# A change to a kernel

A Trainium2 kernel in raw Bass. Each change is traced through the code before it is run; then its result is given, and at the end why.

## The inputs

From the reference program:

~~~python
D_MODEL = 1024
BATCH = 1
SEQ = 128
DEPTH = 2
DEC_BATCH = 1
DEC_SEQ = 128
PAST_LEN = 128
GRID_W = 64
N_MIXERS = 2
N_ATTN_LAYERS = (DEPTH + N_MIXERS - 1) // N_MIXERS
N_CONV_LAYERS = DEPTH // N_MIXERS
N_HEADS = 8
HEAD_DIM = 64
V_DIM = 2 * HEAD_DIM
ROPE_THETA = 10000.0
Q_BLOCK = 128
CONV_WIDTH = 31
N_EXPERTS = 16
N_GROUPS = 4
EXPERTS_PER_GROUP = N_EXPERTS // N_GROUPS
TOP_K = 2
D_EXPERT = 512
EPS = 1e-6
kernel_name = 'hybrid_diffattn_conformer_moe_prefix_dit_step'
_drawn_inputs = setup_inputs
def setup_inputs(seed: int = 0) -> dict:
    key = jax.random.key(seed)
    ks = list(jax.random.split(key, 40))
    def nrm(i, shape, scale):
        return jax.random.normal(ks[i], shape, jnp.float32) * scale
    D = D_MODEL
    return {
        'x_prompt': nrm(0, (BATCH, SEQ, D), 1.0),
        'x_sample': nrm(1, (DEC_BATCH, DEC_SEQ, D), 1.0),
        'cache_k': nrm(2, (DEC_BATCH, N_ATTN_LAYERS, PAST_LEN, N_HEADS, 2 * HEAD_DIM), 1.0),
        'cache_v': nrm(3, (DEC_BATCH, N_ATTN_LAYERS, PAST_LEN, N_HEADS, V_DIM), 1.0),
        'c': nrm(4, (DEC_BATCH, D), 1.0),
        'c_ctx': nrm(5, (D,), 1.0),
        'norm1_g': 1.0 + nrm(6, (DEPTH, D), 0.02),
        'norm2_g': 1.0 + nrm(7, (DEPTH, D), 0.02),
        'ada_w': nrm(8, (DEPTH, D, 6 * D), 0.5 * D ** -0.5),
        'ada_b': nrm(9, (DEPTH, 6 * D), 0.01),
        'attn_w_qkv': nrm(10, (N_ATTN_LAYERS, D, 3 * D), D ** -0.5),
        'attn_w_o': nrm(11, (N_ATTN_LAYERS, D, D), D ** -0.5),
        'attn_lambda_q1': nrm(12, (N_ATTN_LAYERS, HEAD_DIM), 0.1),
        'attn_lambda_k1': nrm(13, (N_ATTN_LAYERS, HEAD_DIM), 0.1),
        'attn_lambda_q2': nrm(14, (N_ATTN_LAYERS, HEAD_DIM), 0.1),
        'attn_lambda_k2': nrm(15, (N_ATTN_LAYERS, HEAD_DIM), 0.1),
        'attn_subln_g': 1.0 + nrm(16, (N_ATTN_LAYERS, V_DIM), 0.02),
        'conv_w_pw1': nrm(17, (N_CONV_LAYERS, D, 2 * D), D ** -0.5),
        'conv_b_pw1': nrm(18, (N_CONV_LAYERS, 2 * D), 0.01),
        'conv_w_dw': nrm(19, (N_CONV_LAYERS, CONV_WIDTH, D), CONV_WIDTH ** -0.5),
        'conv_b_dw': nrm(20, (N_CONV_LAYERS, D), 0.01),
        'conv_ln_g': 1.0 + nrm(21, (N_CONV_LAYERS, D), 0.02),
        'conv_ln_b': nrm(22, (N_CONV_LAYERS, D), 0.01),
        'conv_w_pw2': nrm(23, (N_CONV_LAYERS, D, D), D ** -0.5),
        'conv_b_pw2': nrm(24, (N_CONV_LAYERS, D), 0.01),
        'router_w': nrm(25, (D, N_EXPERTS), D ** -0.5),
        'router_bias': nrm(26, (N_EXPERTS,), 0.01),
        'moe_w_gate': nrm(27, (DEPTH, N_EXPERTS, D, D_EXPERT), D ** -0.5),
        'moe_w_up': nrm(28, (DEPTH, N_EXPERTS, D, D_EXPERT), D ** -0.5),
        'moe_w_down': nrm(29, (DEPTH, N_EXPERTS, D_EXPERT, D), D_EXPERT ** -0.5),
        'final_norm_g': 1.0 + nrm(30, (D,), 0.02),
    }
def setup_inputs(seed=0):
    import zlib
    import numpy as np
    out = dict(_drawn_inputs(seed))
    spreads = {}
    factors = {'norm1_g': 2.8,
     'attn_lambda_q2': 8.396,
     'attn_subln_g': 3.379,
     'conv_b_pw1': 18.183,
     'conv_b_dw': 11.588,
     'conv_ln_g': 10.573,
     'conv_ln_b': 30.456,
     'conv_b_pw2': 8.0,
     'final_norm_g': 7.506,
     'cache_k': 8.0,
     'cache_v': 8.0}
    for name, (base, spread) in spreads.items():
        noise = np.random.default_rng([zlib.crc32(name.encode()), seed]).standard_normal(out[name].shape)
        drawn = base * np.exp(spread * noise) if base else spread * noise
        out[name] = jnp.asarray(drawn.astype(out[name].dtype))
    for name, factor in factors.items():
        out[name] = (out[name] * factor).astype(out[name].dtype)
    return out
~~~

## The kernel

This version passes the check below. Parts that the changes do not touch are left out, as marked.

~~~python
from contextlib import ExitStack
import numpy as np
import concourse.bass as bass
from concourse import mybir
F32 = mybir.dt.float32
F32R = mybir.dt.float32r
I32 = mybir.dt.int32
ALU = mybir.AluOpType
ACT = mybir.ActivationFunctionType
AX = mybir.AxisListType.X
P = 128
D = 1024
DC = D // P
T = 128
HT = T // 2
NH = 8
HD = 64
NE = 16
# ... lines 19 to 21 left out
KW = 31
PAD = KW // 2
# ... lines 24 to 28 left out
FAR = 4096.0
# ... lines 30 to 50 stand in the diff
R_ADA = [0, 12]
R_G1 = [24, 26]
R_G2 = [28, 30]
# ... lines 54 to 56 left out
V_BPW1, V_BDW, V_LNG, V_LNB, V_SUB, V_ALL = 0, 16, 24, 32, 40, 41
def constants():
# ... lines 59 to 69 left out
    cols = np.tile(np.arange(grid_w, dtype=np.float32), T // grid_w)
# ... lines 71 to 82 left out
    return 6 * e - 2 + (half if e == NE else 2 * kind + half)
# ... lines 84 to 90 stand in the diff
    return sum(b < n for b in SPLIT)
# ... lines 92 to 95 left out
def trunk_kernel(nc, a, y_prompt, y_sample, new_k, new_v):
    ctx = ExitStack()
    with ctx:
        base = 16512
        place = [base]
        def at(name, off, shape, dt=F32):
            return nc.alloc_sbuf_tensor_at(name, shape, dt, offset=off)
# ... lines 103 to 108 left out
        ring = sb("ring", [P, RING, 4, 512])
# ... lines 110 to 115 left out
        mod = at("mod", mod_at, [P, 6, D])
        hT_at = take(8192)
        hT = at("hT", hT_at, [P, DC, 2, T])
# ... lines 119 to 124 stand in the diff
        yl = at("yl", mod_at + 4096, [P, 2, 512], F32R)
# ... lines 126 to 142 left out
        probsT = at("probsT", split_at + 12288, [P, 2, 2, P])
# ... lines 144 to 146 left out
        u_pad = at("u_pad", split_at, [P, DC, 2, T + 2 * PAD])
        conv = at("conv", split_at + 10112, [P, DC, 2, T])
# ... lines 149 to 167 left out
        chan = sb("chan", [P, V_ALL])
        wdw = sb("wdw", [P, DC, KW])
        cond = sb("cond", [P, 2, DC])
        silu_c = sb("silu_c", [P, 2, DC])
        lam_in = at("lam_in", mod_at + 20480, [P, 4, HD])
        lam = sb("lam", [P, 8])
        stat = sb("stat", [P, 72])
# ... lines 175 to 184 left out
        bank = [ctx.enter_context(nc.psum_tensor(f"bank{i}", [P, 512], F32)) for i in range(8)]
        ACC, G, U, DN, X = bank[0:4], bank[4], bank[5], bank[6], bank[7]
        def sem(name):
            return ctx.enter_context(nc.semaphore(name))
        landed = [sem(f"landed{i}") for i in range(RING)]
        pe_used = sem("pe_used")
        hi_done, lo_done = sem("hi_done"), sem("lo_done")
        in_first, in_x, in_vec = sem("in_first"), sem("in_x"), sem("in_vec")
        in_cache_k, in_cache_v, in_wdw = sem("in_cache_k"), sem("in_cache_v"), sem("in_wdw")
        out_kv, out_y = sem("out_kv"), sem("out_y")
        act_chain, dve_chain = sem("act_chain"), sem("dve_chain")
# ... lines 196 to 201 stand in the diff
        hT_mm, hT_act, hT_dve = sem("hT_mm"), sem("hT_act"), sem("hT_dve")
        x_mix, x_add, x_moe = sem("x_mix"), sem("x_add"), sem("x_moe")
        qkv_c, qkv_l, roped = sem("qkv_c"), sem("qkv_l"), sem("roped")
        qk_mm, qkT_act, qkT_dve = sem("qk_mm"), sem("qkT_act"), sem("qkT_dve")
        scores_mm, max_done, exp_done = sem("scores_mm"), sem("max_done"), sem("exp_done")
        combined, pT_mm, pT_evac = sem("combined"), sem("pT_mm"), sem("pT_evac")
        pv_mm, o_evac, o_normed, oT_mm, oT_evac = (sem("pv_mm"), sem("o_evac"), sem("o_normed"),
                                                   sem("oT_mm"), sem("oT_evac"))
        sub_ms, sub_rms = sem("sub_ms"), sem("sub_rms")
        wdw_mm, wdw_ready, sig_done, u_done = sem("wdw_mm"), sem("wdw_ready"), sem("sig_done"), sem("u_done")
        pads_zero, conv_dve = sem("pads_zero"), sem("conv_dve")
# ... lines 213 to 226 left out
        def wait_block(eng, n, i=None):
            v = 16 * (n // RING + 1)
            eng.wait_ge(landed[n % RING], v if i is None else i * 16 + v)
        def high(sc, n, i=None):
            k = split_index(n)
            wait_block(sc, n, i)
            if k >= HI:
                sc.wait_ge(pe_used, lin(i, RING, SPLIT[k - HI] + 1))
            sc.activation(w_hi[:, k % HI, :, :], ring[:, n % RING, :, :], ACT.Copy).then_inc(hi_done, 1)
        def low(ve, n, i=None):
            k = split_index(n)
            ve.wait_ge(hi_done, lin(i, SPLITS, k + 1))
            ve.tensor_tensor(w_lo[n % RING][:, :, :], ring[:, n % RING, :, :], w_hi[:, k % HI, :, :],
                             ALU.subtract).then_inc(lo_done, 1)
        def lin(i, per_i, const):
            return const if i is None else i * per_i + const
        def ada_block(layer, n):
            src = a["ada_w"][layer].rearrange("(p c) n -> p c n", c=DC)
            g, hf = n // 2, n % 2
            return src[:, 4 * hf:4 * hf + 4, g * 512:(g + 1) * 512]
        def qkv_block(n):
            src = a["attn_w_qkv"][0].rearrange("(p c) n -> p c n", c=DC)
            g, hf = n // 2, n % 2
            return src[:, 4 * hf:4 * hf + 4, g * 512:(g + 1) * 512]
        def wo_block(n):
            src = a["attn_w_o"][0].rearrange("(c p) n -> p c n", p=P)
            g, hf = n // 2, n % 2
            return src[:, 4 * hf:4 * hf + 4, g * 512:(g + 1) * 512]
        PW1_ORDER = [0, 2, 1, 3]
        def pw1_block(n):
            src = a["conv_w_pw1"][0].rearrange("(p c) n -> p c n", c=DC)
            g, hf = PW1_ORDER[n // 2], n % 2
            return src[:, 4 * hf:4 * hf + 4, g * 512:(g + 1) * 512]
        def pw2_block(n):
            src = a["conv_w_pw2"][0].rearrange("(c p) n -> p c n", p=P)
            g, hf = n // 2, n % 2
            return src[:, 4 * hf:4 * hf + 4, g * 512:(g + 1) * 512]
# ... lines 264 to 273 left out
        def evac_transposed(copy, ni, t, q):
            src = bank[2 * t + q][:, :]
            if ni % 2:
                return copy(hTm[:, 4 * q:4 * q + 4, t, :], src.rearrange("p (c i) -> p c i", c=4))
            return copy(hT[:, 4 * q:4 * q + 4, :, t * HT:(t + 1) * HT],
                        src.rearrange("p (c g i) -> p c g i", c=4, g=2))
        def qk_target(m):
            what, g, q = QK_ITEMS[m]
            return (ckT[:, 4 * q:4 * q + 4, :] if what == 2
                    else (qT, kT)[what][:, 4 * q:4 * q + 4, g, :])
# ... lines 284 to 308 left out
        def _(sp):
            def load(n, src, i=None):
                sp.dma_start(ring[:, n % RING, :, :], src).then_inc(landed[n % RING], 16)
            def free(n, i=None):
                if n >= 0:
                    sp.wait_ge(pe_used, lin(i, RING, n + 1))
            def moe_stream(layer):
                def expert_step(e0, i=None):
                    e = lin(i, 2, e0)
                    for what in ("G0", "G1", "D0", "D1", "U0", "U1"):
                        if (what[0] == "D" and e0 == 0) or (what[0] != "D" and e0 == NE):
                            continue
                        n = BASE_MOE[layer] + expert_place(e0, what)
                        free(n - RING, i)
                        load(n, expert_block(layer, e - 1 if what[0] == "D" else e, what))
                expert_step(0)
                expert_step(1)
                with sp.Fori(0, 6) as i:
                    expert_step(2, i)
                    expert_step(3, i)
                for e0 in range(14, NE + 1):
                    expert_step(e0)
            def overflow(layer):
                sp.wait_ge(routed, 3 * layer + 3)
                n_over = sp.value_load(flag[0:1, 0:1], min_val=0, max_val=1)
                with sp.If(n_over > 0):
                    o = over[layer]
                    for r in range(OVER):
                        with sp.Fori(0, NE) as e:
                            sp.wait_ge(o["dve"], e * OV_DVE + (r * NE * OV_DVE + 1))
                            for j, what in enumerate(("G0", "G1", "U0", "U1", "D0", "D1")):
# ... lines 340 to 370 stand in the diff
                sp.dma_start(mixed(y_sample[0], t, 1), h[HT:P, t, :]).then_inc(out_y, 16)
# ... lines 372 to 374 left out
        def _(pe):
            def row_bcast(out, r, stop):
                return pe.matmul(out, ident[0:R_ALL, r:r + 1].broadcast_to([R_ALL, P]), rows[:, :],
                                 start=True, stop=stop)
            def adaln(layer):
                pe.wait_ge(condT_ready, 4 * layer + 4)
                if layer:
# ... lines 382 to 390 stand in the diff
                                mm = pe.matmul(bank[n % 2][:, :], condT[:, 4 * hf + k, :, :], w[:, k, :],
                                               start=(hf == 0 and k == 0 and part == 0),
# ... lines 393 to 415 stand in the diff
                    for q in range(2):
# ... lines 417 to 423 left out
            def qkv_proj():
                for n in range(6):
                    if n >= 2:
# ... lines 427 to 433 stand in the diff
                                c = 4 * hf + k
                                mm = pe.matmul(bank[4 + 2 * (n % 2) + g][:, :], hT[:, c, g, :],
                                               ring[:, b % RING, k, :], start=(c == 0), stop=(c == DC - 1))
                        mm.then_inc(pe_used, 1)
# ... lines 438 to 455 left out
            def scores(un):
                hd, g = un // 2, un % 2
# ... lines 458 to 464 stand in the diff
                    mm = pe.matmul(out[:, g * P:(g + 1) * P], q, kT[HD * m:HD * m + HD, hd, g, :],
                                   start=True, stop=True)
                mm.then_inc(scores_mm, 1)
            def probs_transpose(un):
# ... lines 469 to 472 left out
                for kc in range(g + 1):
                    mm = pe.transpose(bank[un % 2][:, kc * P:(kc + 1) * P],
                                      probs[:, un % 2, kc * P:(kc + 1) * P], ident)
                mm.then_inc(pT_mm, 1)
            def pv(un):
                hd, g = un // 2, un % 2
                pe.wait_ge(pT_evac, un + 1)
                if un >= 2:
                    pe.wait_ge(o_evac, un - 1)
                for kc in range(g + 1):
                    val = (cache_v_sb[:, hd * P:(hd + 1) * P] if kc < g
                           else qkv[:, g, 2 * D + hd * P:2 * D + (hd + 1) * P])
                    mm = pe.matmul(bank[2 + un % 2][:, 0:P], probsT[:, un % 2, kc, :], val,
                                   start=(kc == 0), stop=(kc == g))
                mm.then_inc(pv_mm, 1)
            def attention():
                qkv_proj()
                qk_transposes()
# ... lines 491 to 502 stand in the diff
                            hd = 4 * q + k
                            mm = pe.transpose(bank[2 * g + q][:, k * P:(k + 1) * P],
# ... lines 505 to 513 stand in the diff
                                c = 4 * hf + k
                                mm = pe.matmul(bank[4 + 2 * n + t][:, :], oT[:, c, t, :],
                                               ring[:, b % RING, k, :], start=(c == 0), stop=(c == DC - 1))
                        mm.then_inc(pe_used, 1)
            def convolution():
                pe.wait_ge(in_wdw, 16)
                for c in range(DC):
# ... lines 521 to 527 stand in the diff
                    wait_block(pe, b + 1)
                    if n == 3:
                        pe.wait_ge(wdw_ready, 1)
                    for k in range(4):
                        for c in range(DC):
                            mm = pe.matmul(bank[2 * n + k // 2][:, (k % 2) * 256:(k % 2) * 256 + 256],
                                           ring[:, (b + c // 4) % RING, c % 4, k * P:(k + 1) * P],
# ... lines 535 to 541 stand in the diff
                pe.wait_ge(squared, 1)
                for c in range(DC):
# ... lines 544 to 555 stand in the diff
                                c = 4 * hf + k
                                mm = pe.matmul(bank[4 + 2 * n + t][:, :], conv_act[:, c, t, :, :],
                                               ring[:, b % RING, k, :], start=False, stop=(c == DC - 1))
                        mm.then_inc(pe_used, 1)
# ... lines 560 to 573 left out
            def experts(layer):
                eo, b0 = NE * layer, BASE_MOE[layer]
# ... lines 576 to 713 left out
# ... lines 714 to 721 stand in the diff
# ... lines 722 to 734 left out
        def _(sc):
            def square_sums(ni):
# ... lines 737 to 740 left out
                sc.activation(stat[:, 4:6], stat[:, 2:4], ACT.Sqrt).then_inc(rms_ready, 1)
            def evac_hT(ni):
                for q in range(2):
                    sc.wait_ge(hT_mm, 4 * ni + q + 1)
                    evac_transposed(lambda o, i_: sc.activation(o, i_, ACT.Copy), ni, 0, q).then_inc(hT_act, 1)
            def adaln(layer):
# ... lines 747 to 777 stand in the diff
# ... lines 778 to 780 left out
                    sc.activation(qk_target(m), bank[m % 4][:, :], ACT.Copy).then_inc(qkT_act, 1)
                for un in range(2 * NH + 2):
                    if un < 2 * NH:
# ... lines 784 to 788 left out
                        else:
# ... lines 790 to 800 stand in the diff
# ... lines 801 to 803 left out
                        sc.activation(probsT[:, v % 2, 0:v % 2 + 1, :], bank[v % 2][:, 0:w],
                                      ACT.Copy).then_inc(pT_evac, 1)
                    if un >= 2:
                        v = un - 2
                        sc.wait_ge(pv_mm, v + 1)
                        sc.activation(h[:, v % 2, (v // 2) * P:(v // 2 + 1) * P], bank[2 + v % 2][:, 0:P],
                                      ACT.Copy).then_inc(o_evac, 1)
                sc.wait_ge(sub_ms, 1)
                sc.activation(stat[:, 32:48], stat[:, 16:32], ACT.Sqrt).then_inc(sub_rms, 1)
                for m in range(4):
                    g, q = m // 2, m % 2
                    sc.wait_ge(oT_mm, m + 1)
                    sc.activation(oT[:, 4 * q:4 * q + 4, :, g * HT:(g + 1) * HT],
                                  bank[m][:, :].rearrange("p (c t i) -> p c t i", c=4, t=2),
                                  ACT.Copy, scale=chan[:, V_SUB:V_SUB + 1]).then_inc(oT_evac, 1)
# ... lines 819 to 830 stand in the diff
                sc.activation(rstd_c[:, :], mean[:, :], ACT.Sqrt).then_inc(std_ready, 1)
                sc.wait_ge(scaled, 1)
                for c in range(DC):
                    sc.activation(conv_act[:, c, :, :, :].rearrange("p t g i -> p g t i"),
                                  conv[:, c, :, :].rearrange("p g (t i) -> p g t i", t=2),
                                  ACT.Silu, bias=chan[:, V_LNB + c:V_LNB + c + 1],
                                  scale=chan[:, V_LNG + c:V_LNG + c + 1]).then_inc(conv_silu, 1)
            def experts(layer):
                eo, b0 = NE * layer, BASE_MOE[layer]
# ... lines 840 to 909 left out
            def overflow(layer):
                o = over[layer]
                n_over = sc.value_load(flag[0:1, 0:1], min_val=0, max_val=1)
                with sc.If(n_over > 0):
                    for r in range(OVER):
                        with sc.Fori(0, NE) as e:
                            sc.wait_ge(o["pe"], e * OV_PE + (r * NE * OV_PE + 2))
                            sc.activation(over_g[0:SLOTS, 0, :], G[0:SLOTS, :], ACT.Silu).then_inc(o["act"], 1)
            for dst, src in SMALL:
                sc.dma_start(dst, src).then_inc(in_vec, 16)
            for t in range(2):
                sc.dma_start(x[0:HT, t, :], mixed(xp, t, 0)).then_inc(in_x, 16)
                sc.dma_start(x[HT:P, t, :], mixed(xl, t, 1)).then_inc(in_x, 16)
            sc.dma_start(cache_v_sb[:, :], a["cache_v"][0, 0].rearrange("t h e -> t (h e)")).then_inc(in_cache_v, 16)
            sc.wait_ge(in_first, IN_FIRST)
            sc.activation(silu_c[:, :, :], cond[:, :, :], ACT.Silu).then_inc(cond_silu, 1)
            sc.wait_ge(lam_sums, 2)
            sc.activation(lam[:, 2:4], lam[:, 0:2], ACT.Exp).then_inc(lam_exp, 1)
# ... lines 928 to 937 stand in the diff
# ... lines 938 to 950 left out
# ... lines 951 to 974 stand in the diff
        def _(ve):
            chain = [0]
            def link(ins):
                chain[0] += 1
                ins.then_inc(dve_chain, 1)
                ve.wait_ge(dve_chain, chain[0])
            def adaln(layer):
# ... lines 982 to 985 left out
                for g in range(2):
# ... lines 987 to 989 left out
# ... lines 990 to 1012 stand in the diff
                ve.wait_ge(rms_ready, ni + 1)
                link(ve.reciprocal(stat[:, 6:8], stat[:, 4:6]))
# ... lines 1015 to 1021 stand in the diff
                    ve.tensor_tensor(h[:, t, :], h[:, t, :], mod[:, 3 * w, :], ALU.add).then_inc(h_ready, 1)
# ... lines 1023 to 1025 left out
            def add_gated(layer, gate):
                for n in range(2):
                    ve.wait_ge(pe_used, BASE_MOE[layer] - 2 + 2 * n)
                    for t in range(2):
                        cols = slice(n * 512, (n + 1) * 512)
                        link(ve.tensor_tensor(h[:, t, cols], bank[4 + 2 * n + t][:, :], mod[:, gate, cols], ALU.mult))
                        ve.tensor_tensor(x[:, t, cols], x[:, t, cols], h[:, t, cols], ALU.add).then_inc(x_mix, 1)
# ... lines 1033 to 1039 stand in the diff
                x1, x2 = qk[:, :, :, 0, :], qk[:, :, :, 1, :]
                cos, sin = (cst[:, c0:c0 + 32].rearrange("p (a f) -> p a f", a=2).unsqueeze(1)
# ... lines 1042 to 1055 left out
                for un in range(2 * NH + 1):
                    if un < 2 * NH:
# ... lines 1058 to 1067 stand in the diff
                        v = un - 1
# ... lines 1069 to 1080 left out
                ve.wait_ge(o_evac, 2 * NH)
                link(ve.tensor_tensor(o_sq[:, :, :], h[:, :, :], h[:, :, :], ALU.mult))
                link(ve.reduce_sum(stat[:, 16:32], o_sq[:, :, :].rearrange("p g (n e) -> p (g n) e", n=NH), AX))
                ve.tensor_scalar(stat[:, 16:32], stat[:, 16:32], 1.0 / P, EPS, ALU.mult, ALU.add).then_inc(sub_ms, 1)
                ve.wait_ge(sub_rms, 1)
                link(ve.reciprocal(stat[:, 56:72], stat[:, 32:48]))
# ... lines 1087 to 1092 stand in the diff
                  .then_inc(wdw_ready, 1)
                ve.wait_ge(pads_zero, 2)
                for cc in range(DC):
                    q, k = cc // 4, cc % 4
                    ve.wait_ge(sig_done, cc + 1)
                    ve.scalar_tensor_tensor(out=u_pad[:, cc, :, PAD:PAD + T],
                                            in0=bank[4 * q + k // 2][:, (k % 2) * 256:(k % 2) * 256 + 256]
                                            .rearrange("p (g i) -> p g i", g=2),
# ... lines 1101 to 1108 stand in the diff
                ve.tensor_tensor(all_c, all_c, mean[:, :].unsqueeze(1).broadcast_to([P, DC, 2 * T]),
# ... lines 1110 to 1114 left out
                ve.wait_ge(std_ready, 1)
# ... lines 1116 to 1121 stand in the diff
                link(ve.tensor_tensor(scratch, v, top.unsqueeze(2).broadcast_to(shape), ALU.is_equal))
                link(ve.tensor_tensor(scratch, scratch, prio.unsqueeze(1).broadcast_to(shape), ALU.mult))
# ... lines 1124 to 1352 left out
~~~

## The check

Each version is built for the chip and then run in the instruction-level simulator with its race detector on. The run must end, and the outputs must be finite and agree with the reference within bounds. A version can fail by a data race, a semaphore race, a deadlock, NaN or inf, wrong values, a read of memory that it has not written, or a refusal by the build. The simulator fills memory that was never written with NaN and refuses most reads of bytes that still belong to an earlier tile.

## Change 1, to the kernel above

~~~diff
--- before.py
+++ after.py
@@ -30,21 +30,25 @@
 BIG = 1e30
 RING = 12
 HI = 5
-ADA_BLOCKS = 24
+ADA_BLOCKS = 12
 QKV_BLOCKS = 12
 WO_BLOCKS = 4
 PW1_BLOCKS = 8
 PW2_BLOCKS = 4
 MOE_BLOCKS = 96
-MIX0_BLOCKS = ADA_BLOCKS + QKV_BLOCKS + WO_BLOCKS
-MIX1_BLOCKS = ADA_BLOCKS + PW1_BLOCKS + PW2_BLOCKS
-BASE_MIX = [0, MIX0_BLOCKS + MOE_BLOCKS]
-BASE_MOE = [MIX0_BLOCKS, MIX0_BLOCKS + MOE_BLOCKS + MIX1_BLOCKS]
+MIX0_BLOCKS = ADA_BLOCKS + QKV_BLOCKS + ADA_BLOCKS + WO_BLOCKS
+MIX1_BLOCKS = ADA_BLOCKS + PW1_BLOCKS + ADA_BLOCKS + PW2_BLOCKS
+BASE_ADA1 = [0, MIX0_BLOCKS + MOE_BLOCKS]
+BASE_PROJ = [BASE_ADA1[k] + ADA_BLOCKS for k in range(2)]
+BASE_ADA2 = [BASE_PROJ[0] + QKV_BLOCKS, BASE_PROJ[1] + PW1_BLOCKS]
+BASE_OUT = [BASE_ADA2[k] + ADA_BLOCKS for k in range(2)]
+BASE_MOE = [BASE_OUT[0] + WO_BLOCKS, BASE_OUT[1] + PW2_BLOCKS]
+ADA2_BANK = [6, 2]
+ADA2_STEP = 3
 C_ID, C_ONE, C_TRI, C_SLOT, C_COS, C_SIN, C_PR4, C_PR16 = 0, 128, 256, 384, 512, 544, 576, 580
 C_OVER = 596
 C_FOLD = C_OVER + 64
 C_ALL = C_FOLD + P
-CONV_DVE = DC
 OV_DVE, OV_PE = 18, 5
 QK_ITEMS = [(2, 0, 0), (2, 0, 1), (1, 0, 0), (1, 0, 1), (0, 0, 0), (0, 0, 1),
             (0, 1, 0), (0, 1, 1), (1, 1, 0), (1, 1, 1)]
@@ -84,7 +88,7 @@
 NATIVE = "U1"
 NOT_SPLIT = {BASE_MOE[k] + expert_place(e, NATIVE) for k in range(2) for e in range(NE)}
 for k in range(2):
-    NOT_SPLIT |= set(range(BASE_MIX[k] + ADA_BLOCKS, BASE_MOE[k]))
+    NOT_SPLIT |= set(range(BASE_PROJ[k], BASE_MOE[k]))
 SPLIT = [n for n in range(BASE_MOE[1] + MOE_BLOCKS) if n not in NOT_SPLIT]
 SPLITS = 10
 def split_index(n):
@@ -119,6 +123,7 @@
         hTm = at("hTm", hT_at, [P, DC, 2, P])
         moe_tmp = at("moe_tmp", hT_at, [P, 4, 512])
         condT = at("condT", hT_at, [P, DC, 4, 32], F32R)
+        condM = at("condM", hT_at, [P, DC, 2, HT])
         ada_part = at("ada_part", hT_at + 4096, [P, 2, 512])
         xs = at("xs", hT_at, [P, 2, DC, P], F32R)
         yh = at("yh", mod_at, [P, 2, 512], F32R)
@@ -196,6 +201,8 @@
         cond_silu, condT_ready = sem("cond_silu"), sem("condT_ready")
         ada_mm, part_evac, ada_evac = sem("ada_mm"), sem("part_evac"), sem("ada_evac")
         ada_gmm, ada_gcopy = sem("ada_gmm"), sem("ada_gcopy")
+        ada2_evac, scale2_done = sem("ada2_evac"), sem("scale2_done")
+        condM_ready = sem("condM_ready")
         chan_mm, chan_ready = sem("chan_mm"), sem("chan_ready")
         lam_sums, lam_exp = sem("lam_sums"), sem("lam_exp")
         ssq, ms_ready, rms_ready, h_ready = sem("ssq"), sem("ms_ready"), sem("rms_ready"), sem("h_ready")
@@ -340,31 +347,22 @@
                                 sp.dma_start(over_w[:, j, :, :], expert_block(layer, e, what)).then_inc(o["w"], 16)
             for dst, src in FIRST:
                 sp.dma_start(dst, src).then_inc(in_first, 16)
-            for n in range(ADA_BLOCKS):
-                free(n - RING)
-                load(n, ada_block(0, n))
-            for n in range(QKV_BLOCKS):
-                free(ADA_BLOCKS + n - RING)
-                load(ADA_BLOCKS + n, qkv_block(n))
-            for n in range(WO_BLOCKS):
-                free(ADA_BLOCKS + QKV_BLOCKS + n - RING)
-                load(ADA_BLOCKS + QKV_BLOCKS + n, wo_block(n))
-            moe_stream(0)
-            overflow(0)
-            b = BASE_MIX[1]
-            for n in range(ADA_BLOCKS):
-                free(b + n - RING)
-                load(b + n, ada_block(1, n))
-            b += ADA_BLOCKS
-            for n in range(PW1_BLOCKS):
-                free(b + n - RING)
-                load(b + n, pw1_block(n))
-            b += PW1_BLOCKS
-            for n in range(PW2_BLOCKS):
-                free(b + n - RING)
-                load(b + n, pw2_block(n))
-            moe_stream(1)
-            overflow(1)
+            for layer, proj, n_proj, out, n_out in ((0, qkv_block, QKV_BLOCKS, wo_block, WO_BLOCKS),
+                                                    (1, pw1_block, PW1_BLOCKS, pw2_block, PW2_BLOCKS)):
+                for n in range(ADA_BLOCKS):
+                    free(BASE_ADA1[layer] + n - RING)
+                    load(BASE_ADA1[layer] + n, ada_block(layer, n))
+                for n in range(n_proj):
+                    free(BASE_PROJ[layer] + n - RING)
+                    load(BASE_PROJ[layer] + n, proj(n))
+                for n in range(ADA_BLOCKS):
+                    free(BASE_ADA2[layer] + n - RING)
+                    load(BASE_ADA2[layer] + n, ada_block(layer, ADA_BLOCKS + n))
+                for n in range(n_out):
+                    free(BASE_OUT[layer] + n - RING)
+                    load(BASE_OUT[layer] + n, out(n))
+                moe_stream(layer)
+                overflow(layer)
             sp.wait_ge(h_ready, 10)
             for t in range(2):
                 sp.dma_start(mixed(y_prompt[0], t, 0), h[0:HT, t, :]).then_inc(out_y, 16)
@@ -382,9 +380,9 @@
                     pe.wait_ge(x_moe, layer)
                 def products(n):
                     if n >= 2:
-                        pe.wait_ge(part_evac, 12 * layer + n - 1)
+                        pe.wait_ge(part_evac, 6 * layer + n - 1)
                     for hf in range(2):
-                        b = BASE_MIX[layer] + 2 * n + hf
+                        b = BASE_ADA1[layer] + 2 * n + hf
                         pe.wait_ge(lo_done, split_index(b) + 1)
                         for k in range(4):
                             for part, w in enumerate((w_hi[:, split_index(b) % HI], w_lo[b % RING][:, :, :])):
@@ -393,23 +391,39 @@
                                                stop=(hf == 1 and k == 3 and part == 1))
                         mm.then_inc(pe_used, 1)
                 def fold(n):
-                    pe.wait_ge(part_evac, 12 * layer + n + 1)
+                    pe.wait_ge(part_evac, 6 * layer + n + 1)
                     if n >= 4:
-                        pe.wait_ge(ada_evac, 12 * layer + n - 3)
+                        pe.wait_ge(ada_evac, 6 * layer + n - 3)
                     row_bcast(bank[2 + n % 4][:, :], R_ADA[layer] + n, False)
                     pe.matmul(bank[2 + n % 4][:, :], cst[:, C_FOLD:C_FOLD + P], ada_part[:, n % 2, :],
                               start=False, stop=True).then_inc(ada_mm, 1)
-                    i, j = n // 6, n % 6
-                    if j in (2, 3):
-                        if i or layer:
-                            pe.wait_ge(ada_evac, 12 * layer + 6 * i + j - 6 + 1)
-                        row_bcast(bank[4 + j][:, :], (R_G2 if i else R_G1)[layer] + j - 2, True)\
-                            .then_inc(ada_gmm, 1)
-                for n in range(13):
-                    if n < 12:
+                    if n in (2, 3):
+                        row_bcast(bank[4 + n][:, :], R_G1[layer] + n - 2, True).then_inc(ada_gmm, 1)
+                for n in range(7):
+                    if n < 6:
                         products(n)
                     if n:
                         fold(n - 1)
+            def ada2_chunk(layer, c):
+                n, k = c // DC, c % DC
+                b = BASE_ADA2[layer] + c // 4
+                out = bank[ADA2_BANK[layer] + n % 2][:, :]
+                if k == 0:
+                    if n == 0:
+                        pe.wait_ge(condM_ready, layer + 1)
+                    if n >= 2:
+                        pe.wait_ge(ada2_evac, 6 * layer + n - 1)
+                    row_bcast(out, R_ADA[layer] + 6 + n, False)
+                if k % 4 == 0:
+                    wait_block(pe, b)
+                mm = pe.matmul(out, condM[:, k, :, :], ring[:, b % RING, k % 4, :],
+                               start=False, stop=(k == DC - 1))
+                if k % 4 == 3:
+                    mm.then_inc(pe_used, 1)
+            def ada2_weights(layer):
+                pe.wait_ge(ada2_evac, 6 * layer + 6)
+                for q in range(2):
+                    row_bcast(bank[2 + q][:, :], R_G2[layer] + q, True).then_inc(ada_gmm, 1)
             def transpose_h(ni):
                 for t in range(2):
                     pe.wait_ge(h_ready, 2 * ni + t + 1)
@@ -427,7 +441,7 @@
                         pe.wait_ge(qkv_c, n - 1)
                         pe.wait_ge(qkv_l, n - 1)
                     for hf in range(2):
-                        b = ADA_BLOCKS + 2 * n + hf
+                        b = BASE_PROJ[0] + 2 * n + hf
                         wait_block(pe, b)
                         for k in range(4):
                             for g in range(2):
@@ -458,7 +472,7 @@
                 if un >= 2:
                     pe.wait_ge(exp_done, 2 * (un - 1))
                 for m in range(2):
-                    out = bank[4 + 2 * (un % 2) + m]
+                    out = bank[4 + un % 2][:, 256 * m:256 * (m + 1)]
                     q = qT[HD * m:HD * m + HD, hd, g, :]
                     if g == 1:
                         pe.matmul(out[:, 0:P], q, ckT[HD * m:HD * m + HD, hd, :], start=True, stop=True)
@@ -491,12 +505,15 @@
                 for un in range(2 * NH + 2):
                     if un < 2 * NH:
                         scores(un)
+                        for c in range(ADA2_STEP * un, ADA2_STEP * (un + 1)):
+                            ada2_chunk(0, c)
                     if 1 <= un <= 2 * NH:
                         probs_transpose(un - 1)
                     if un >= 2:
                         pv(un - 2)
                 pe.wait_ge(o_normed, 1)
                 pe.wait_ge(pT_evac, 2 * NH)
+                pe.wait_ge(ada2_evac, 6)
                 for g in range(2):
                     for q in range(2):
                         for k in range(4):
@@ -505,9 +522,10 @@
                                               h[:, g, hd * P:(hd + 1) * P], ident)
                         mm.then_inc(oT_mm, 1)
                 pe.wait_ge(oT_evac, 4)
+                ada2_weights(0)
                 for n in range(2):
                     for hf in range(2):
-                        b = ADA_BLOCKS + QKV_BLOCKS + 2 * n + hf
+                        b = BASE_OUT[0] + 2 * n + hf
                         wait_block(pe, b)
                         for k in range(4):
                             for t in range(2):
@@ -521,7 +539,7 @@
                     mm = pe.transpose(X[:, c * KW:(c + 1) * KW], wdw_rows[:, c * P:(c + 1) * P],
                                       ident[0:KW, 0:KW])
                 mm.then_inc(wdw_mm, 1)
-                b0 = BASE_MIX[1] + ADA_BLOCKS
+                b0 = BASE_PROJ[1]
                 for n in range(4):
                     b = b0 + 2 * n
                     wait_block(pe, b)
@@ -535,7 +553,10 @@
                                            hT[:, c, :, :], start=(c == 0), stop=(c == DC - 1))
                             if k == 3 and c % 4 == 3:
                                 mm.then_inc(pe_used, 1)
-                pe.wait_ge(conv_dve, CONV_DVE * KW)
+                pe.wait_ge(sig_done, 4)
+                for c in range(6 * DC):
+                    ada2_chunk(1, c)
+                pe.wait_ge(conv_dve, DC * KW)
                 for c in range(DC):
                     mm = pe.matmul(bank[0][:, 0:256], ones, conv[:, c, :, :], start=(c == 0), stop=(c == DC - 1))
                 mm.then_inc(sum_mm, 1)
@@ -544,12 +565,13 @@
                     mm = pe.matmul(bank[1][:, 0:256], ones, conv_sq[:, c, :, :], start=(c == 0),
                                    stop=(c == DC - 1))
                 mm.then_inc(var_mm, 1)
+                ada2_weights(1)
                 pe.wait_ge(conv_silu, DC)
                 for n in range(2):
                     for t in range(2):
                         row_bcast(bank[4 + 2 * n + t][:, :], R_PW2 + n, False)
                     for hf in range(2):
-                        b = b0 + PW1_BLOCKS + 2 * n + hf
+                        b = BASE_OUT[1] + 2 * n + hf
                         wait_block(pe, b)
                         for k in range(4):
                             for t in range(2):
@@ -714,8 +736,8 @@
             pe.wait_ge(chan_ready, 2)
             for layer in range(2):
                 adaln(layer)
-                pe.wait_ge(ada_evac, 12 * layer + 12)
-                pe.wait_ge(ada_gcopy, 4 * layer + 4)
+                pe.wait_ge(ada_evac, 6 * layer + 6)
+                pe.wait_ge(ada_gcopy, 2 * layer + 2)
                 transpose_h(2 * layer)
                 if layer == 0:
                     attention()
@@ -747,31 +769,38 @@
                 if layer:
                     sc.wait_ge(x_moe, layer)
                 def part(n):
-                    sc.wait_ge(pe_used, BASE_MIX[layer] + 2 * n + 2)
+                    sc.wait_ge(pe_used, BASE_ADA1[layer] + 2 * n + 2)
                     if n >= 2:
-                        sc.wait_ge(ada_mm, 12 * layer + n - 1)
+                        sc.wait_ge(ada_mm, 6 * layer + n - 1)
                     sc.activation(ada_part[:, n % 2, :], bank[n % 2][:, :], ACT.Copy).then_inc(part_evac, 1)
                 def weights(n):
-                    i, j = n // 6, n % 6
-                    if j in (2, 3):
-                        q = j - 2
-                        sc.wait_ge(ada_gmm, 4 * layer + 2 * i + q + 1)
-                        sc.activation(mod[:, 3 * i + 1, q * 512:(q + 1) * 512], bank[6 + q][:, :],
+                    if n in (2, 3):
+                        sc.wait_ge(ada_gmm, 4 * layer + n - 1)
+                        sc.activation(mod[:, 1, (n - 2) * 512:(n - 1) * 512], bank[4 + n][:, :],
                                       ACT.Copy).then_inc(ada_gcopy, 1)
-                for n in range(14):
-                    if n < 12:
-                        high(sc, BASE_MIX[layer] + 2 * n)
-                        high(sc, BASE_MIX[layer] + 2 * n + 1)
-                    if 1 <= n < 13:
+                for n in range(8):
+                    if n < 6:
+                        high(sc, BASE_ADA1[layer] + 2 * n)
+                        high(sc, BASE_ADA1[layer] + 2 * n + 1)
+                    if 1 <= n < 7:
                         part(n - 1)
                     if n >= 2:
                         weights(n - 2)
+            def ada2_cond(layer):
+                sc.wait_ge(pe_used, BASE_ADA2[layer])
+                sc.activation(condM[:, :, :, :], silu_c[:, :, :].rearrange("p g c -> p c g").unsqueeze(3)
+                              .broadcast_to([P, DC, 2, HT]), ACT.Copy).then_inc(condM_ready, 1)
+            def ada2_copy(layer, n):
+                sc.wait_ge(pe_used, BASE_ADA2[layer] + 2 * n + 2)
+                sc.activation(mod[:, 3 + n // 2, (n % 2) * 512:(n % 2) * 512 + 512],
+                              bank[ADA2_BANK[layer] + n % 2][:, :], ACT.Copy).then_inc(ada2_evac, 1)
             def attention():
                 for n in range(6):
-                    sc.wait_ge(pe_used, ADA_BLOCKS + 2 * n + 2)
+                    sc.wait_ge(pe_used, BASE_PROJ[0] + 2 * n + 2)
                     sc.activation(qkv[:, 0, n * 512:(n + 1) * 512], bank[4 + 2 * (n % 2)][:, :],
                                   ACT.Copy).then_inc(qkv_c, 1)
                 sc.wait_ge(qkv_c, 6)
+                ada2_cond(0)
                 sc.dma_start(new_k, qkv[:, 0, D:2 * D]).then_inc(out_kv, 16)
                 sc.dma_start(new_v, qkv[:, 0, 2 * D:3 * D]).then_inc(out_kv, 16)
                 for m in range(0, len(QK_ITEMS), 2):
@@ -790,11 +819,14 @@
                             sc.wait_ge(qk_mm, len(QK_ITEMS))
                         for m in range(2):
                             sc.activation(probs[:, un % 2, m * 256:m * 256 + w],
-                                          bank[4 + 2 * (un % 2) + m][:, 0:w], ACT.Exp,
+                                          bank[4 + un % 2][:, 256 * m:256 * m + w], ACT.Exp,
                                           bias=stat[:, 8 + 2 * (un % 2) + m:9 + 2 * (un % 2) + m],
                                           scale=HD ** -0.5,
                                           accum_out=stat[:, 12 + 2 * (un % 2) + m:13 + 2 * (un % 2) + m])\
                               .then_inc(exp_done, 1)
+                    for n in range(6):
+                        if (DC * n + DC - 1) // ADA2_STEP == un - 1:
+                            ada2_copy(0, n)
                     if 1 <= un <= 2 * NH:
                         v = un - 1
                         w = (v % 2 + 1) * P
@@ -819,12 +851,15 @@
             def convolution():
                 for cc in range(DC):
                     q, k = cc // 4, cc % 4
-                    sc.wait_ge(pe_used, BASE_MIX[1] + ADA_BLOCKS + 4 * q + 4)
+                    sc.wait_ge(pe_used, BASE_PROJ[1] + 4 * q + 4)
                     if cc >= 2:
                         sc.wait_ge(u_done, cc - 1)
                     sc.activation(sig[:, cc % 2, :], bank[4 * q + 2 + k // 2][:, (k % 2) * 256:(k % 2) * 256 + 256],
                                   ACT.Sigmoid, bias=chan[:, V_BPW1 + DC + cc:V_BPW1 + DC + cc + 1])\
                       .then_inc(sig_done, 1)
+                ada2_cond(1)
+                for n in range(6):
+                    ada2_copy(1, n)
                 sc.wait_ge(centred, 1)
                 sc.activation(conv_sq[:, :, :, :], conv[:, :, :, :], ACT.Square).then_inc(squared, 1)
                 sc.wait_ge(var_ready, 1)
@@ -928,10 +963,10 @@
             for layer in range(2):
                 adaln(layer)
                 if layer:
-                    sc.wait_ge(pe_used, BASE_MIX[1] + ADA_BLOCKS)
+                    sc.wait_ge(pe_used, BASE_PROJ[1])
                     sc.dma_start(wdw_rows[:, :], a["conv_w_dw"][0]).then_inc(in_wdw, 16)
                 else:
-                    sc.wait_ge(pe_used, ADA_BLOCKS)
+                    sc.wait_ge(pe_used, BASE_PROJ[0])
                     sc.dma_start(cache_k_sb[:, :], a["cache_k"][0, 0].rearrange("t h e -> t (h e)"))\
                       .then_inc(in_cache_k, 16)
                     sc.wait_ge(in_x, 64)
@@ -951,24 +986,9 @@
                 overflow(layer)
             sc.wait_ge(x_moe, 2)
             square_sums(4)
-        def depthwise(eng, chunks, done):
-            n = len(chunks)
-            for k in range(KW):
-                for ci, c in enumerate(chunks):
-                    if k:
-                        eng.wait_ge(done, (k - 1) * n + ci + 1)
-                    shifted = u_pad[:, c, :, k:k + T]
-                    if k == 0:
-                        ins = eng.tensor_scalar(conv[:, c, :, :], shifted, wdw[:, c, 0:1],
-                                                chan[:, V_BDW + c:V_BDW + c + 1], ALU.mult, ALU.add)
-                    else:
-                        ins = eng.scalar_tensor_tensor(out=conv[:, c, :, :], in0=shifted,
-                                                       scalar=wdw[:, c, k:k + 1], in1=conv[:, c, :, :],
-                                                       op0=ALU.mult, op1=ALU.add)
-                    ins.then_inc(done, 1)
         @block.gpsimd
         def _(pool):
-            pool.wait_ge(pe_used, BASE_MIX[1] + ADA_BLOCKS)
+            pool.wait_ge(pe_used, BASE_PROJ[1])
             for lo in (0, PAD + T):
                 pool.memset(u_pad[:, :, :, lo:lo + PAD], 0.0).then_inc(pads_zero, 1)
         @block.vector
@@ -990,23 +1010,29 @@
                     ve.tensor_tensor(condT[:, :, 2 * g + 1, :], c32, condT[:, :, 2 * g, :],
                                      ALU.subtract).then_inc(condT_ready, 1)
                 def finish(n):
-                    i, j = n // 6, n % 6
-                    ve.wait_ge(ada_mm, 12 * layer + n + 1)
-                    dst = mod[:, 3 * i + j // 2, (j % 2) * 512:(j % 2) * 512 + 512]
+                    ve.wait_ge(ada_mm, 6 * layer + n + 1)
+                    dst = mod[:, n // 2, (n % 2) * 512:(n % 2) * 512 + 512]
                     src = bank[2 + n % 4][:, :]
-                    if j in (2, 3):
-                        ve.wait_ge(ada_gcopy, 4 * layer + 2 * i + j - 1)
+                    if n in (2, 3):
+                        ve.wait_ge(ada_gcopy, 2 * layer + n - 1)
                         ins = ve.scalar_tensor_tensor(out=dst, in0=src, scalar=1.0, in1=dst,
                                                       op0=ALU.add, op1=ALU.mult)
                     else:
                         ins = ve.tensor_copy(dst, src)
                     ins.then_inc(ada_evac, 1)
-                for n in range(14):
-                    if n < 12:
-                        low(ve, BASE_MIX[layer] + 2 * n)
-                        low(ve, BASE_MIX[layer] + 2 * n + 1)
+                for n in range(8):
+                    if n < 6:
+                        low(ve, BASE_ADA1[layer] + 2 * n)
+                        low(ve, BASE_ADA1[layer] + 2 * n + 1)
                     if n >= 2:
                         finish(n - 2)
+            def ada2_scale(layer):
+                ve.wait_ge(ada_gmm, 4 * layer + 4)
+                for q in range(2):
+                    cols = slice(q * 512, (q + 1) * 512)
+                    ve.scalar_tensor_tensor(out=mod[:, 4, cols], in0=mod[:, 4, cols], scalar=1.0,
+                                            in1=bank[2 + q][:, :], op0=ALU.add, op1=ALU.mult)\
+                      .then_inc(scale2_done, 1)
             def rms(ni):
                 ve.wait_ge(ssq, 2 * ni + 2)
                 ve.tensor_scalar(stat[:, 2:4], stat[:, 0:2], 1.0 / D, EPS, ALU.mult, ALU.add).then_inc(ms_ready, 1)
@@ -1015,7 +1041,10 @@
             def norm_mod(ni):
                 layer, w = ni // 2, ni % 2
                 rms(ni)
-                ve.wait_ge(ada_evac, 12 * layer + 6 * w + 4)
+                if w:
+                    ve.wait_ge(scale2_done, 2 * layer + 2)
+                else:
+                    ve.wait_ge(ada_evac, 6 * layer + 4)
                 for t in range(2):
                     link(ve.scalar_tensor_tensor(out=h[:, t, :], in0=x[:, t, :], scalar=stat[:, 6 + t:7 + t],
                                                  in1=mod[:, 3 * w + 1, :], op0=ALU.mult, op1=ALU.mult))
@@ -1033,7 +1062,7 @@
                 ve.wait_ge(x_mix, 4 * layer + 4)
             def attention():
                 for n in range(6):
-                    ve.wait_ge(pe_used, ADA_BLOCKS + 2 * n + 2)
+                    ve.wait_ge(pe_used, BASE_PROJ[0] + 2 * n + 2)
                     ve.tensor_copy(qkv[:, 1, n * 512:(n + 1) * 512], bank[5 + 2 * (n % 2)][:, :]).then_inc(qkv_l, 1)
                 ve.wait_ge(qkv_l, 6)
                 qk = qkv[:, 1, 0:2 * D].rearrange("p (n a two f) -> p n a two f", n=32, a=2, two=2)
@@ -1058,10 +1087,8 @@
                         b = un % 2
                         w = (b + 1) * P
                         ve.wait_ge(scores_mm, un + 1)
-                        for m in range(2):
-                            ins = ve.reduce_max(stat[:, 48 + 2 * b + m:49 + 2 * b + m],
-                                                bank[4 + 2 * b + m][:, 0:w], AX)
-                        link(ins)
+                        link(ve.reduce_max(stat[:, 48 + 2 * b:50 + 2 * b],
+                                           bank[4 + b][:, :].rearrange("p (m w) -> p m w", m=2)[:, :, 0:w], AX))
                         ve.tensor_scalar(stat[:, 8 + 2 * b:10 + 2 * b], stat[:, 48 + 2 * b:50 + 2 * b],
                                          -HD ** -0.5, None, ALU.mult).then_inc(max_done, 1)
                     if un:
@@ -1087,6 +1114,22 @@
                 o = h[:, :, :].rearrange("p g (n e) -> p (g n) e", n=NH)
                 ve.tensor_tensor(o, o, stat[:, 56:72].unsqueeze(2).broadcast_to([P, 16, P]), ALU.mult)\
                   .then_inc(o_normed, 1)
+                ada2_scale(0)
+            def depthwise(q):
+                for k in range(KW):
+                    for ci in range(4):
+                        c = 4 * q + ci
+                        if k:
+                            ve.wait_ge(conv_dve, 4 * (KW * q + k - 1) + ci + 1)
+                        shifted = u_pad[:, c, :, k:k + T]
+                        if k == 0:
+                            ins = ve.tensor_scalar(conv[:, c, :, :], shifted, wdw[:, c, 0:1],
+                                                   chan[:, V_BDW + c:V_BDW + c + 1], ALU.mult, ALU.add)
+                        else:
+                            ins = ve.scalar_tensor_tensor(out=conv[:, c, :, :], in0=shifted,
+                                                          scalar=wdw[:, c, k:k + 1], in1=conv[:, c, :, :],
+                                                          op0=ALU.mult, op1=ALU.add)
+                        ins.then_inc(conv_dve, 1)
             def convolution():
                 ve.wait_ge(wdw_mm, 1)
                 ve.tensor_copy(wdw[:, :, :], X[:, 0:DC * KW].rearrange("p (c k) -> p c k", c=DC))\
@@ -1101,8 +1144,9 @@
                                             scalar=chan[:, V_BPW1 + cc:V_BPW1 + cc + 1],
                                             in1=sig[:, cc % 2, :].rearrange("p (g i) -> p g i", g=2),
                                             op0=ALU.add, op1=ALU.mult).then_inc(u_done, 1)
-                ve.wait_ge(u_done, DC)
-                depthwise(ve, range(CONV_DVE), conv_dve)
+                    if k == 3:
+                        ve.wait_ge(u_done, 4 * q + 4)
+                        depthwise(q)
                 ve.wait_ge(sum_mm, 1)
                 link(ve.tensor_scalar(mean[:, :], bank[0][:, 0:256], 1.0 / D, None, ALU.mult))
                 all_c = conv[:, :, :, :].rearrange("p c g i -> p c (g i)")
@@ -1116,6 +1160,7 @@
                 link(ve.reciprocal(rstd_c[:, :], rstd_c[:, :]))
                 ve.tensor_tensor(all_c, all_c, rstd_c[:, :].unsqueeze(1).broadcast_to([P, DC, 2 * T]),
                                  ALU.mult).then_inc(scaled, 1)
+                ada2_scale(1)
             def first_max(out, v, n, prio, scratch, top):
                 shape = [P, 2, n]
                 link(ve.tensor_reduce(top, v, AX, ALU.max))
~~~

### Trace

1. Hunks.
- Constants: ADA_BLOCKS 12. BASE_ADA1=[0,136], BASE_PROJ=[12,148], BASE_ADA2=[24,156], BASE_OUT=[36,168], BASE_MOE=[40,172], ADA2_BANK=[6,2].
- NOT_SPLIT now holds blocks 12..39 and 148..171.
- `condM` [P,8,2,64] fp32 aliases hT_at; new semaphores ada2_evac, scale2_done, condM_ready.
- SP: load order ada1, proj, ada2, out.
- PE adaln: 6 groups; new `ada2_chunk` (banks 6/7, 2/3), `ada2_weights` (banks 2/3); wait `ada_gcopy >= 2*layer+2`.
- PE scores: both halves in bank[4+un%2]; ada2 chunks interleaved; convolution gains `sig_done >= 4` and 48 chunks.
- ACT: adaln halved; `ada2_cond`, `ada2_copy` write condM, mod[:,3..5]; exp reads the new layout.
- Pool: renamed base.
- DVE: finish halved, `ada2_scale`, norm_mod waits, merged reduce_max, depthwise split by q.

2. Ring counts. BASE_MOE equals the old values (24+12+4=40; 40+96+36=172), so `add_gated` waits 38, 40, 170, 172 still match the out blocks. ada2_chunk increments pe_used at k=3 and k=7: c=3 gives 25, c=7 gives 26, c=47 gives 36. `ada2_copy(0,n)` waits 26..36. Block 24 needs pe_used>=13, reached in qkv_proj. Counts agree.

3. adaln counts. ada_gmm: 2 from fold, 2 from ada2_weights per layer: 1,2 | 3,4 | 5,6 | 7,8. `weights` waits 4*layer+n-1 = 1,2,5,6; `ada2_scale` waits 4, 8. ada_gcopy: finish waits 1,2,3,4. The removed wait before the gain broadcast guarded a second use of banks 6/7 in the same adaln; layer 1 is covered by `pe.wait_ge(x_moe, layer)`. All waits are reachable and exact.

4. condM over hT, layer 0. `ada2_cond` waits `pe_used >= 24`, the last qkv matmul reading hT. The PSUM page of the Trainium skill states that matmuls complete in program order, so all hT reads are done. condM is written whole by that activation, PE waits condM_ready. Next writer hTm follows x_mix, after out-projection. Columns g*64+i match the mixed partition layout of `x[0:HT]`, `x[HT:P]`. Closed. Layer 1: `pe_used >= 156` covers the pw1 reads of hT.

5. Attention, liveness. ada2_copy(0,n) sits at un=(8n+7)//3+1 = 3,6,8,11,14,16. PE starts n=2 at c=16, un=5, waiting ada2_evac>=1 (ACT un=3, which needs exp(3) and pe_used 26 from PE un=2). n=3: c=24, un=8, needs copy 1 (ACT un=6; c=15 at PE un=5). n=5: c=40, un=13, needs copy 3 (ACT un=11). No cycle.

6. Attention, banks. Does the first row_bcast into bank 6 or 7 collide with the qkv evacuation (n=5 used banks 6, 7)? condM_ready follows `qkv_c >= 6`, freeing bank 6. Bank 7 is read under qkv_l; rope follows `qkv_l >= 6` and the wait in qk_transposes is in omitted lines. The passing scores wrote bank 7 at un=1, before c=8 at un=2, so that order is at least as late. Out-projection writes 6/7 after `ada2_evac >= 6`.
Scores share one bank with start=True, stop=True each; nothing accumulates, so cleared bits lose no data. `exp_done >= 2*(un-1)` frees the bank; reduce_max precedes exp through max_done (wait omitted).

7. mod[:,5] over lam_in (mod_at+20480). Copy n=4 follows PE adaln, which waits DVE's ada_evac; the position of the lam_sums ops on DVE is omitted.

8. ada2_weights(0) writes banks 2/3 after `oT_evac >= 4`; DVE reads after ada_gmm>=4; mod[:,4] is covered because PE waited ada2_evac>=6 first. Next PE write of banks 2/3 is transpose_h after h_ready. Closed.

9. Convolution, pw1 banks. n=0: banks 0,1 (values, q=0); n=1: banks 2,3 (gates, q=0); n=2: 4,5; n=3: 6,7. Readers: ACT sigmoid cc=0..3 reads `bank[4*q+2+k//2]` = 2,2,3,3; DVE reads `bank[4*q+k//2]` = 0,0,1,1 for q=0, 4,4,5,5 for q=1. `pe.wait_ge(sig_done, 4)` frees banks 2,3 for ada2_chunk(1,·). The first row_bcast also waits condM_ready>=2. Closed.

10. Convolution, liveness. ACT cc=6 waits u_done>=5, produced by DVE after depthwise(0). ada2_cond(1) follows cc=7. depthwise needs u_done, pads_zero, wdw only. PE chunks wait on ACT copies, which wait pe_used 158..168. PE then waits conv_dve>=248. depthwise waits: q=0,k=1,ci=0 →1, the first op; q=1,k=1,ci=0 → 4*31+1=125, the first op of q=1; last q=1,k=30,ci=3 → 4*60+4=244, which is op (k=29,ci=3): 124+116+4=244. Total 248. Exact.

11. Does the depthwise split drop an ordering? depthwise(0) reads wdw, written by DVE's own copy with wdw_ready. In the passing code, PE waited wdw_ready at n==3, sig cc=4 waited that block, and `u_done >= 8` carried the order to depthwise. Now depthwise(0) starts after `ve.wait_ge(u_done, 4)`. Chain: u cc=0..3 wait sig_done 1..4; sig cc=0..3 wait `pe_used >= 148+4 = 152`, the end of n=1, and u_done. `pe.wait_ge(wdw_ready, 1)` stands only at `n == 3`, whose increments are 155, 156. So no semaphore chain runs from wdw_ready to depthwise(0), and no printed DVE line waits on wdw_ready: lines 1093-1094 go from the increment to `pads_zero`.

12. Is an order implied otherwise? DVE waits on u_done>=4, incremented at completion of its own later instructions. The copy was issued earlier on the same queue. The VectorE page of the Trainium skill says a same-engine read-after-write is unsafe without a semaphore between consecutive ops, and that one intervening DVE op removes the staleness. Here four ops intervene, and a completion wait on the last of them stands before the read. The PSUM page calls the VectorE queue strict FIFO. The hazard of step 11 is therefore closed by `ve.wait_ge(u_done, 4 * q + 4)`: the first link looked broken, the same-engine completion wait replaces it.

13. conv at split_at+10112 is written from depthwise(0) earlier than before. u_pad takes 8*2*158*4=10112 bytes, no overlap. The addresses of sig and wdw_rows are omitted; wdw_rows is consumed before wdw_mm. sig is still in use for cc=4..7, and its place cannot be formed from printed lines.

14. ada2_weights(1) writes banks 2/3 after ada2_evac>=12. pw2 row_bcast into 4..7 follows conv_silu. ada2_copy(1,·) overwrites mod[:,3..5] long after layer 0's x_moe. ada2_scale(1) has one PSUM input, legal. `add_gated` reads gate 2, last evacuated under ada_evac, which PE awaited.

15. Same-engine write on mod[:,4]: ada2_scale then norm_mod waits scale2_done 2, 4. Closed. The ada2 matmul is plain fp32 on both operands, as qkv is; accuracy does not drop.

16. Weighing. No wait is unreachable and no bank reuse in printed lines is unguarded. The riskiest new accesses are the wdw read in depthwise(0), closed by `ve.wait_ge(u_done, 4 * q + 4)`, and the bank 2/3 reuse, closed by `pe.wait_ge(sig_done, 4)` and `pe.wait_ge(ada2_evac, 6 * layer + n - 1)`. A residual race could lie in omitted aliases. The forecast is a pass.

Verdict before the run: it passes the check (chance of passing: 62 in 100).

### Result

The version failed with a data race.

~~~text
PsumBankConflict: PSUM bank conflict (core 0): PE WRITE(bank4) and the earlier PE WRITE(bank4) both use PSUM bank 4, partitions 0-31, and nothing orders them: the earlier instruction is PE instruction #264 and engine PE is only synchronized with PE instructions through #263. PSUM collision: two Tensor Engine matmuls from different row tiles (stationary operands at SBUF partitions 0 and 64, tiling mode 64x128) write the same PSUM bank quadrant (partitions 0-127 and 0-127) without ordering. The PE array runs different row tiles of one tiling mode concurrently; on trn2 this is NRT error 1004 (PSUM_COLLISION) at 4 or more fp32 columns per matmul and silently wrong sums at 1-2 columns.
Prior Instruction I-1125 :  PE Matmult wait:S[in_cache_v]>=16 out=[dt.float32@bank4_set:[[512, 128], [1, 128]]] in=[dt.float32@kT_87_set:[[2048, 64], [1, 128]], dt.float32@qT_86_set:[[2048, 64], [1, 128]]] start_tensor_calc=True stop_tensor_calc=True tile_size=(64, 128) tile_position=(0, 0) 
Current Instruction I-1126 :  PE Matmult out=[dt.float32@bank4_set+256:[[512, 128], [1, 128]]] in=[dt.float32@kT_87_set+131072:[[2048, 64], [1, 128]], dt.float32@qT_86_set+131072:[[2048, 64], [1, 128]]] start_tensor_calc=True stop_tensor_calc=True tile_size=(64, 128) tile_position=(64, 0)  update:S[scores_mm]++1
~~~

## Trying a fix

The message names two PE writes of bank 4: I-1125 with operands at partition 0, tile_position (0, 0), and I-1126 with operands at partition 64, tile_position (64, 0). They are the m=0 and m=1 halves of `scores(0)`: `qT[HD * m:HD * m + HD, hd, g, :]` places each half in its own row tile. Bank `4 + 2 * (un % 2) + m` used to separate them. The changed line `out = bank[4 + un % 2][:, 256 * m:256 * (m + 1)]` puts both in one bank, where disjoint columns do not help and queue order is not enough. The m=1 half must wait until the m=0 half has completed. A PE semaphore between them supplies that in every unit, while banks 6 and 7 stay with `ada2_chunk` and scores stay double-buffered. No other printed pair has this slip.

~~~diff
--- before.py
+++ after.py
@@ -204,4 +204,5 @@
         ada2_evac, scale2_done = sem("ada2_evac"), sem("scale2_done")
         condM_ready = sem("condM_ready")
+        half_scored = sem("half_scored")
         chan_mm, chan_ready = sem("chan_mm"), sem("chan_ready")
         lam_sums, lam_exp = sem("lam_sums"), sem("lam_exp")
@@ -479,4 +480,7 @@
                     mm = pe.matmul(out[:, g * P:(g + 1) * P], q, kT[HD * m:HD * m + HD, hd, g, :],
                                    start=True, stop=True)
+                    if m == 0:
+                        mm.then_inc(half_scored, 1)
+                        pe.wait_ge(half_scored, un + 1)
                 mm.then_inc(scores_mm, 1)
             def probs_transpose(un):
~~~

Each unit raises `half_scored` once, on the last matmul of its first half, and the wait for `un + 1` follows at once, so the count is exact and the wait is reachable. When g is 1, both matmuls of a half share a row tile. `scores_mm` keeps its count. One more semaphore is used. The main risk is a second fault behind this early one: `condM` over the hT bytes, or the earlier depthwise writes, against tiles placed in left-out lines. Chance of passing: 71 in 100.

The patched version passed the check.

The run confirms the cause and the count of `half_scored`; it was not run on a chip. The wait orders the two halves, so it cures the fault. It gives up the overlap of their row tiles and keeps the whole change. Bank `4 + m` for every unit, with `exp_done` awaited to `2 * un` and the readers moved along, would give up the double buffer instead. The aliases the forecast feared stand in left-out lines; the run reported no fault there.

## Why change 1 failed

The deciding rule is on the Trainium skill's page "PSUM — Partial Sum Buffer": different row tiles may not access one PSUM bank at the same time, and software must order them. Before the change, `bank[4 + 2 * (un % 2) + m]` gave each row tile its own bank. A chip would be harmed: that page reports error 1004 from 4 fp32 columns per matmul, and these write 128 (not run on a chip).

The trace in hindsight. Step 6 stopped short: "Scores share one bank with start=True, stop=True each; nothing accumulates, so cleared bits lose no data." That holds, but the step tested only the written-bits and the readers, and left out whether two matmuls on one queue can collide. Step 4's fact, completion in program order, does not exclude overlap in time. The printed slice `HD * m:HD * m + HD` with `HD = 64` was enough to show two row tiles. Step 16's "no bank reuse in printed lines is unguarded" is therefore false. The ring, `ada_gmm`, `ada2_evac` and `conv_dve` counts recount correctly. The message says nothing about the `wdw` order of steps 11 and 12; the patched version leaves those lines as they were and passes.

To carry over. When a change moves the outputs of two matmuls into one PSUM bank, read the start partitions of their operands: if they are partial-height operands that start at different partitions (here 0-63 and 64-127), they are different row tiles, and where they run in one tiling mode and write the same bank quadrant they need separate banks, or a wait or an explicit drain between them, even at disjoint columns.
